# A change to a kernel

A Trainium2 kernel in Tile. Each change is traced through the code before it is run; then its result is given, and at the end why.

## The reference

~~~python
import math
import jax, jax.numpy as jnp
from jax import lax
import numpy as np
D_MODEL = 2048
BATCH = 1
SEQ = 512
DEPTH = 1
CHUNK = 64
Q_BLOCK = 128
EPS = 1e-6
A_WIDTH = D_MODEL // 2
A_HEAD_DIM = 128
A_HEADS = A_WIDTH // A_HEAD_DIM
B_WIDTH = D_MODEL // 2
B_HEADS = 8
B_VDIM = B_WIDTH // B_HEADS
B_QKDIM = B_VDIM // 2
SPLIT_SIZES = [A_WIDTH, A_WIDTH, A_WIDTH, A_WIDTH,
               B_WIDTH, B_WIDTH, B_WIDTH, B_WIDTH,
               D_MODEL, D_MODEL]
N_IN = sum(SPLIT_SIZES)
kernel_name = "hgrn2_diffattn_gated_hybrid"
def rms_norm(x, gain):
    xf = x.astype(jnp.float32)
    y = xf * lax.rsqrt(jnp.mean(xf * xf, axis=-1, keepdims=True) + EPS)
    return (y * gain.astype(jnp.float32)).astype(x.dtype)
def hgrn2_mixer(q, f_logit, inp, lb, out_gain):
    Bsz, T, _ = q.shape
    n = T // CHUNK
    f32 = jnp.float32
    z = f_logit.astype(f32)
    lbf = lb.astype(f32)
    q = jax.nn.silu(q.astype(f32))
    log_f = jnp.log(lbf + (1.0 - lbf) * jax.nn.sigmoid(z))
    k = (1.0 - lbf) * jax.nn.sigmoid(-z)
    v = inp.astype(f32)
    def split(t):
        return t.reshape(Bsz, n, CHUNK, A_HEADS, A_HEAD_DIM).transpose(1, 0, 3, 2, 4)
    causal = jnp.tril(jnp.ones((CHUNK, CHUNK), dtype=bool))
    def step(S, xs):
        qc, kc, vc, lfc = xs
        b = jnp.cumsum(lfc, axis=2)
        diff = b[:, :, :, None, :] - b[:, :, None, :, :]
        decay = jnp.where(causal[None, None, :, :, None],
                          jnp.exp(jnp.minimum(diff, 0.0)), 0.0)
        scores = jnp.einsum('bhtd,bhsd,bhtsd->bhts', qc, kc, decay)
        intra = jnp.einsum('bhts,bhsv->bhtv', scores, vc)
        inter = jnp.einsum('bhtd,bhdv->bhtv', qc * jnp.exp(b), S)
        b_last = b[:, :, -1:, :]
        k_dec = kc * jnp.exp(b_last - b)
        S_new = S * jnp.exp(b_last[:, :, 0, :, None]) + jnp.einsum('bhsd,bhsv->bhdv', k_dec, vc)
        return S_new, intra + inter
    S0 = jnp.zeros((Bsz, A_HEADS, A_HEAD_DIM, A_HEAD_DIM), f32)
    _, out = lax.scan(step, S0, (split(q), split(k), split(v), split(log_f)))
    out = out.transpose(1, 0, 3, 2, 4).reshape(Bsz, T, A_HEADS, A_HEAD_DIM)
    out = rms_norm(out, out_gain)
    return out.reshape(Bsz, T, A_WIDTH)
def diff_attention(q, k, v, q_gain, k_gain, lam_vecs, subln_gain, lambda_init):
    Bsz, T, _ = q.shape
    f32 = jnp.float32
    q = rms_norm(q.reshape(Bsz, T, B_HEADS, 2, B_QKDIM), q_gain).astype(f32)
    k = rms_norm(k.reshape(Bsz, T, B_HEADS, 2, B_QKDIM), k_gain).astype(f32)
    q = q.transpose(0, 2, 1, 3, 4)
    k = k.transpose(0, 2, 1, 3, 4)
    v = v.astype(f32).reshape(Bsz, T, B_HEADS, B_VDIM).transpose(0, 2, 1, 3)
    lv = lam_vecs.astype(f32)
    lam = (jnp.exp(jnp.sum(lv[0] * lv[1])) - jnp.exp(jnp.sum(lv[2] * lv[3])) + lambda_init)
    slopes = jnp.exp2(-8.0 * (jnp.arange(B_HEADS, dtype=f32) + 1.0) / B_HEADS)
    scale = B_QKDIM ** -0.5
    outs = []
    for blk in range(T // Q_BLOCK):
        q0 = blk * Q_BLOCK
        kend = q0 + Q_BLOCK
        qb = q[:, :, q0:kend]
        kb = k[:, :, :kend]
        s = jnp.einsum('bhqcd,bhkcd->bhcqk', qb, kb) * scale
        tq = q0 + jnp.arange(Q_BLOCK)
        tk = jnp.arange(kend)
        dist = jnp.abs(tq[:, None] - tk[None, :]).astype(f32)
        allowed = (tk[None, :] // CHUNK) <= (tq[:, None] // CHUNK)
        s = s - (slopes[:, None, None] * dist)[None, :, None]
        s = jnp.where(allowed[None, None, None], s, -jnp.inf)
        p = jax.nn.softmax(s, axis=-1)
        w = p[:, :, 0] - lam * p[:, :, 1]
        outs.append(jnp.einsum('bhqk,bhkv->bhqv', w, v[:, :, :kend]))
    o = jnp.concatenate(outs, axis=2)
    o = rms_norm(o, subln_gain) * (1.0 - lambda_init)
    return o.transpose(0, 2, 1, 3).reshape(Bsz, T, B_WIDTH)
def setup_inputs(seed: int = 0) -> dict:
    key = jax.random.key(seed)
    ks = jax.random.split(key, 12)
    f32 = jnp.float32
    nrm = lambda k, s, sc: jax.random.normal(k, s, f32) * sc
    return {
        "x": nrm(ks[0], (BATCH, SEQ, D_MODEL), 1.0),
        "norm_w": 1.0 + nrm(ks[1], (DEPTH, D_MODEL), 0.02),
        "w_in": nrm(ks[2], (DEPTH, D_MODEL, N_IN), D_MODEL ** -0.5),
        "a_lower_bound": nrm(ks[3], (DEPTH + 1, A_WIDTH), 0.1),
        "a_out_norm": 1.0 + nrm(ks[4], (DEPTH, A_HEAD_DIM), 0.02),
        "b_q_norm": 1.0 + nrm(ks[5], (DEPTH, B_QKDIM), 0.02),
        "b_k_norm": 1.0 + nrm(ks[6], (DEPTH, B_QKDIM), 0.02),
        "b_lambda": nrm(ks[7], (DEPTH, 4, B_QKDIM), 0.1),
        "b_subln": 1.0 + nrm(ks[8], (DEPTH, B_VDIM), 0.02),
        "w_branch_a": nrm(ks[9], (DEPTH, A_WIDTH, D_MODEL), A_WIDTH ** -0.5),
        "w_branch_b": nrm(ks[10], (DEPTH, B_WIDTH, D_MODEL), B_WIDTH ** -0.5),
        "w_out": nrm(ks[11], (DEPTH, D_MODEL, D_MODEL), D_MODEL ** -0.5),
    }
def reference(x, norm_w, w_in, a_lower_bound, a_out_norm, b_q_norm, b_k_norm,
              b_lambda, b_subln, w_branch_a, w_branch_b, w_out):
    split_idx = [int(v) for v in np.cumsum(SPLIT_SIZES)[:-1]]
    lb_all = jnp.cumsum(jax.nn.softmax(a_lower_bound.astype(jnp.float32), axis=0), axis=0)
    for l in range(DEPTH):
        h = rms_norm(x, norm_w[l])
        proj = jnp.einsum('btd,dn->btn', h, w_in[l])
        (a_q, a_f, a_i, a_g, b_q, b_k, b_v, b_g,
         gate_a, gate_b) = jnp.split(proj, split_idx, axis=-1)
        ya = hgrn2_mixer(a_q, a_f, a_i, lb_all[l], a_out_norm[l]).astype(x.dtype) * jax.nn.silu(a_g)
        lambda_init = 0.8 - 0.6 * math.exp(-0.3 * l)
        yb = diff_attention(b_q, b_k, b_v, b_q_norm[l], b_k_norm[l], b_lambda[l],
                            b_subln[l], lambda_init).astype(x.dtype) * jax.nn.silu(b_g)
        ya = jnp.einsum('btw,wd->btd', ya, w_branch_a[l])
        yb = jnp.einsum('btw,wd->btd', yb, w_branch_b[l])
        mixed = jax.nn.sigmoid(gate_a) * ya + jax.nn.sigmoid(gate_b) * yb
        x = x + jnp.einsum('btd,de->bte', mixed, w_out[l])
    return x
_drawn_inputs = setup_inputs
def setup_inputs(seed=0):
    import zlib
    import numpy as np
    out = dict(_drawn_inputs(seed))
    spreads = {}
    factors = {'norm_w': 4.162,
     'a_lower_bound': 8.0,
     'a_out_norm': 8.0,
     'b_q_norm': 8.0,
     'b_k_norm': 8.0,
     'b_subln': 8.0}
    for name, (base, spread) in spreads.items():
        noise = np.random.default_rng([zlib.crc32(name.encode()), seed]).standard_normal(out[name].shape)
        drawn = base * np.exp(spread * noise) if base else spread * noise
        out[name] = __import__('jax').numpy.asarray(drawn.astype(out[name].dtype))
    for name, factor in factors.items():
        out[name] = (out[name] * factor).astype(out[name].dtype)
    return out
~~~

## The kernel

This version passes the check below. Parts that the changes do not touch are left out, as marked.

~~~python
import math
from collections import deque
from contextlib import ExitStack
import concourse.bass as bass
import concourse.tile as tile
from concourse import mybir
from concourse.masks import make_identity
from concourse._compat import with_exitstack
F32 = mybir.dt.float32
F32R = mybir.dt.float32r
U8 = mybir.dt.uint8
AF = mybir.ActivationFunctionType
ALU = mybir.AluOpType
AX = mybir.AxisListType
P = 128
T = 512
NT = T // P
D = 2048
NK = D // P
WA = 1024
NWA = WA // P
HEADS = 8
QK = 64
EPS = 1e-6
LAM0 = 0.8 - 0.6 * math.exp(0.0)
BIG = 1e30
KC = 2
NSLOT = 49
NBIG = 24
PRIO = 3000
LEVELS = (2, 8, 32)
LEAD = 480
C_NW = 0
C_LB = 16
C_AG = 32
C_QG = 33
C_KG = 34
C_SG = 35
C_LAM = 36
N_SMALL = C_LAM + 4 * QK
class Slots:
    def __init__(self, pool, n, name="s", shape=(P, T)):
        self.pool, self.free, self.count, self.name, self.shape = pool, deque(range(n)), 0, name, shape
    def get(self, dt=F32, shape=None, ring=None):
        i = (self.free if ring is None else ring).popleft()
        self.count += 1
        t = self.pool.tile(list(shape or self.shape), dt, name=f"{self.name}{i}_{self.count}",
                           tag=f"{self.name}{i}")
        return t, i
    def put(self, *slots):
        for _, i in slots:
            self.free.append(i)
@with_exitstack
def hybrid_block(ctx: ExitStack, tc: tile.TileContext, xT, w_in, w_a, w_b, w_out,
                 smalls, cbase, cmask, outT):
    nc = tc.nc
    MUL, ADD, SUB = ALU.mult, ALU.add, ALU.subtract
    lead = ctx.enter_context(tc.tile_pool(name="lead", bufs=1))
    bpool = ctx.enter_context(tc.tile_pool(name="bpool", bufs=1))
    spool = ctx.enter_context(tc.tile_pool(name="spool", bufs=1))
    qmp = ctx.enter_context(tc.tile_pool(name="qmp", bufs=2))
    const = ctx.enter_context(tc.tile_pool(name="const", bufs=1))
    small = ctx.enter_context(tc.tile_pool(name="small", bufs=4))
    ps_acc = ctx.enter_context(tc.tile_pool(name="ps_acc", bufs=4, space=bass.MemoryType.PSUM))
    ps_mix = ctx.enter_context(tc.tile_pool(name="ps_mix", bufs=4, space=bass.MemoryType.PSUM))
    dram = ctx.enter_context(tc.tile_pool(name="dram", bufs=1, space=bass.MemoryType.DRAM))
    slots = Slots(spool, NSLOT)
    bigs = Slots(bpool, NBIG, "b", (P, 2, T))
    raws, his, los = deque((16, 17)), deque((18, 19, 20)), deque((21, 22, 23))
    def acc_tile():
        return ps_acc.tile([P, T], F32, name="acc", tag="acc")
    def mix_tile():
        return ps_mix.tile([P, T], F32, name="mix", tag="mix")
    sm = lead.tile([P, LEAD], F32, name="sm")
    nc.scalar.dma_start(out=sm[:, 0:C_LAM], in_=smalls[:, 0:C_LAM])
    ident = const.tile([P, P], F32, name="ident")
    make_identity(nc, ident)
    ones = const.tile([P, P], F32, name="ones")
    nc.vector.memset(ones, 1.0)
    mhalf = const.tile([P, 8], F32, name="mhalf")
    nc.vector.memset(mhalf, -0.5)
    warm = const.tile([P, 1], F32, name="warm")
    nc.scalar.activation(out=warm, in_=ones[:, 0:1], func=AF.Exp)
    ps0 = mix_tile()
    for i in range(14):
        nc.tensor.matmul(ps0[:, 0:P], lhsT=ones, rhs=ones, start=True, stop=True)
    masks_s = slots.get(U8, (P, 4, 384))
    masks = masks_s[0]
    def load_masks():
        for i in range(4):
            mi = slots.get(mybir.dt.int32)
            nc.sync.dma_start(out=mi[0][:, 0:384], in_=cmask[:, i, :])
            nc.gpsimd.tensor_copy(out=masks[:, i, :], in_=mi[0][:, 0:384])
            slots.put(mi)
    hs_hi = [bigs.get(F32R) for _ in range(NK // 2)]
    hs_lo = [bigs.get(F32R) for _ in range(NK // 2)]
    h_hi = [hs_hi[k // 2][0][:, k % 2, :] for k in range(NK)]
    h_lo = [hs_lo[k // 2][0][:, k % 2, :] for k in range(NK)]
    xacc_s = slots.get()
    xacc = xacc_s[0]
    rstd_t = const.tile([P, NT], F32, name="rstd_t")
    rstdB = const.tile([P, T], F32, name="rstdB")
    def load_h(k, xs):
        sq = slots.get()
        x_t = xs[0]
        nw = sm[:, C_NW + k:C_NW + k + 1]
        nc.scalar.activation(out=h_hi[k], in_=x_t, func=AF.Copy, scale=nw)
        nc.vector.scalar_tensor_tensor(out=h_lo[k], in0=x_t, scalar=nw, in1=h_hi[k].bitcast(F32),
                                       op0=MUL, op1=SUB)
        if k == 0:
            nc.scalar.activation(out=xacc, in_=x_t, func=AF.Square)
        else:
            nc.scalar.activation(out=sq[0], in_=x_t, func=AF.Square)
            nc.vector.tensor_tensor(out=xacc, in0=xacc, in1=sq[0], op=ADD)
        slots.put(xs, sq)
    def make_rstd():
        ps = mix_tile()
        for i in range(NT):
            nc.tensor.matmul(ps[:, i:i + 1], lhsT=xacc[:, i * P:(i + 1) * P], rhs=ones[:, 0:1],
                             start=True, stop=True)
        nc.vector.tensor_scalar(out=rstd_t, in0=ps[:, 0:NT], scalar1=1.0 / D, scalar2=EPS, op0=MUL, op1=ADD)
        nc.gpsimd.tensor_tensor(out=rstd_t, in0=rstd_t, in1=mhalf[:, 0:NT], op=ALU.pow)
        ps2 = mix_tile()
        dg = slots.get()
        for i in range(NT):
            nc.vector.tensor_scalar(out=dg[0][:, i * P:(i + 1) * P], in0=ident,
                                    scalar1=rstd_t[:, i:i + 1], scalar2=None, op0=MUL)
            nc.tensor.matmul(ps2[:, i * P:(i + 1) * P], lhsT=ones, rhs=dg[0][:, i * P:(i + 1) * P],
                             start=True, stop=True)
        nc.vector.tensor_copy(out=rstdB, in_=ps2)
        slots.put(dg, xacc_s)
    later, recent = [], []
    def gemm(wsrc, nk, a_hi, a_lo, stationary_w, evac, before=None, after=None, done=None, turn_at=1):
        accs = [acc_tile() for _ in range(4)]
        nb = nk // KC
        for kb in range(nb):
            if kb == turn_at:
                while later:
                    later.pop(0)()
            three = [bigs.get(ring=raws), bigs.get(F32R, ring=his), bigs.get(F32R, ring=los)]
            raw, whi, wlo = (t for t, _ in three)
            if before is not None:
                before(kb, wsrc(raw, kb))
            else:
                for dst, src in wsrc(raw, kb):
                    nc.sync.dma_start(out=dst, in_=src)
            with tc.high_priority(offset=PRIO):
                step = 1 if before is not None and kb == 0 else KC
                for c in range(0, KC, step):
                    cs = slice(c, c + step)
                    nc.scalar.activation(out=whi[:, cs, :], in_=raw[:, cs, :], func=AF.Copy)
                    nc.vector.tensor_tensor(out=wlo[:, cs, :], in0=raw[:, cs, :], in1=whi[:, cs, :].bitcast(F32),
                                            op=SUB)
# ... lines 154 to 156 left out
            for j in range(4):
                for c in range(KC):
                    k = kb * KC + c
                    js = slice(j * P, (j + 1) * P)
                    if stationary_w:
                        prods = ((whi[:, c, js], a_hi[k]), (whi[:, c, js], a_lo[k]), (wlo[:, c, js], a_hi[k]))
                    else:
                        prods = ((a_hi[k][:, js], whi[:, c, :]), (a_hi[k][:, js], wlo[:, c, :]),
                                 (a_lo[k][:, js], whi[:, c, :]))
# ... lines 166 to 171 left out
            for ring, (_, i) in zip((raws, his, los), three):
                ring.append(i)
            recent[:] = [whi[:, 0, :]]
            if done is not None:
                done(kb)
    def cols(w, c0):
        def src(raw, kb):
            rows = w[kb * KC * P:(kb + 1) * KC * P, c0:c0 + T].rearrange("(c p) n -> p c n", p=P)
            return [(raw, rows)]
        return src
    def two_cols(w, c0, c1):
        def src(raw, kb):
            r = []
            for i, c in enumerate((c0, c1)):
                rows = w[kb * KC * P:(kb + 1) * KC * P, c:c + T // 2].rearrange("(c p) n -> p c n", p=P)
                r.append((raw[:, :, i * (T // 2):(i + 1) * (T // 2)], rows))
            return r
        return src
    def evac_rows(tiles):
        def evac(j, acc):
            s = slots.get()
            nc.scalar.activation(out=s[0], in_=acc, func=AF.Copy, scale=rstd_t[:, j:j + 1])
            tiles.append(s)
        return evac
    def evac_cols(tiles):
        def evac(j, acc):
            s = slots.get()
            nc.vector.tensor_tensor(out=s[0], in0=acc, in1=rstdB, op=MUL)
            tiles.append(s)
        return evac
    def silu(aps):
        n = aps[0].shape[1]
        sg = [slots.get() for _ in aps]
        for a, g in zip(aps, sg):
            nc.scalar.activation(out=g[0][:, 0:n], in_=a, func=AF.Sigmoid)
        for a, g in zip(aps, sg):
            nc.vector.tensor_tensor(out=a, in0=a, in1=g[0][:, 0:n], op=MUL)
        slots.put(*sg)
    def finish(o, gates, gain, rz, dest):
        sq = slots.get()
        ss = small.tile([P, NT], F32, name="ss", tag="ss")
        rr = small.tile([P, NT], F32, name="rr", tag="rr")
        nc.scalar.activation(out=sq[0], in_=o, func=AF.Square)
        nc.vector.tensor_reduce(out=ss, in_=sq[0].rearrange("p (i v) -> p i v", i=NT), axis=AX.X, op=ADD)
        if rz is None:
            nc.vector.tensor_scalar(out=ss, in0=ss, scalar1=1.0 / P, scalar2=EPS, op0=MUL, op1=ADD)
            nc.gpsimd.tensor_tensor(out=rr, in0=ss, in1=mhalf[:, 0:NT], op=ALU.pow)
        else:
            nc.vector.tensor_tensor(out=ss, in0=ss, in1=rz, op=MUL)
            nc.vector.tensor_tensor(out=ss, in0=ss, in1=rz, op=MUL)
            nc.vector.tensor_scalar(out=ss, in0=ss, scalar1=1.0 / P, scalar2=EPS, op0=MUL, op1=ADD)
            nc.gpsimd.tensor_tensor(out=rr, in0=ss, in1=mhalf[:, 0:NT], op=ALU.pow)
            nc.vector.tensor_tensor(out=rr, in0=rr, in1=rz, op=MUL)
        y = sq[0]
        for i in range(NT):
            nc.vector.scalar_tensor_tensor(out=y[:, i * P:(i + 1) * P], in0=o[:, i * P:(i + 1) * P],
                                           scalar=rr[:, i:i + 1], in1=gates[i],
                                           op0=MUL, op1=MUL)
        def turn():
            yt = mix_tile()
            for i in range(NT):
                nc.tensor.transpose(yt[:, i * P:(i + 1) * P], y[:, i * P:(i + 1) * P], ident)
            slots.put(sq)
            yh, yl = slots.get(F32R), slots.get(F32R)
            nc.scalar.activation(out=yh[0], in_=yt, func=AF.Copy, scale=gain)
            nc.vector.scalar_tensor_tensor(out=yl[0], in0=yt, scalar=gain, in1=yh[0].bitcast(F32), op0=MUL, op1=SUB)
            for n, y_t in enumerate((yh, yl)):
                nc.sync.dma_start(out=y_d[dest[0], n, dest[1]], in_=y_t[0].bitcast(F32))
            slots.put(yh, yl)
        later.append(turn)
    scores_s = [slots.get(F32, (P, NT, P)) for _ in range(2)]
    for s, _ in scores_s:
        nc.gpsimd.memset(s, 0.0)
    def mix_a(head, q, sp, sn, vg, hh, dest):
        sc = scores_s[head % 2][0]
        k = sn[0]
        nc.vector.tensor_scalar(out=k, in0=k, scalar1=omlb[:, head:head + 1], scalar2=None, op0=MUL)
        pf = sp[0]
        nc.scalar.activation(out=pf, in_=pf, func=AF.Ln, scale=omlb[:, head:head + 1], bias=lb[:, head:head + 1])
        nc.vector.tensor_scalar(out=pf, in0=pf, scalar1=0.0, scalar2=None, op0=ALU.min)
        S = slots.get()
# ... lines 253 to 255 left out
        qm = qmp.tile([P, 2 * T // 4 * 3], F32, name="qm", tag="qm")
        qv = q[0].rearrange("p (g m) -> p g m", m=2)
        mv = qm.rearrange("p (g m) -> p g m", m=3)
        nc.scalar.activation(out=sv[:, :, 1], in_=pv[:, :, 1], func=AF.Exp)
        nc.gpsimd.tensor_copy(out=mv[:, :, 0:2], in_=qv)
        nc.vector.tensor_tensor(out=mv[:, :, 2], in0=qv[:, :, 1], in1=sv[:, :, 1], op=MUL)
        def scores(level, kt, qm):
            c = (1,) + LEVELS
            c = c[level]
            for half in range(2):
# ... lines 266 to 272 left out
                if level == 0:
                    parts = ((0, 2, 0), (1, 2, 2))
                    w = 3
                    n = 2
                else:
                    parts = ((c, 4 * c, 0), (2 * c, 4 * c, 3 * c), (3 * c, 4 * c, 5 * c))
                    w = 6 * c
# ... lines 280 to 288 left out
        nc.gpsimd.tensor_copy(out=sv[:, :, 0], in_=pv[:, :, 1])
        nc.vector.tensor_tensor(out=pv[:, :, 1], in0=pv[:, :, 1], in1=pv[:, :, 0], op=ADD)
        def double(c):
            p4 = pf.rearrange("p (g m c) -> p g m c", m=2, c=c)
            s4 = sf.rearrange("p (g m c) -> p g m c", m=2, c=c)
            n = T // (2 * c)
            nc.vector.tensor_tensor(out=s4[:, :, 0, :], in0=s4[:, :, 0, :],
                                    in1=p4[:, :, 1, c - 1:c].broadcast_to([P, n, c]), op=ADD)
            nc.vector.tensor_tensor(out=p4[:, :, 1, :], in0=p4[:, :, 1, :],
                                    in1=p4[:, :, 0, c - 1:c].broadcast_to([P, n, c]), op=ADD)
        for level, c in enumerate(LEVELS):
            G = T // (4 * c)
            kt, et = slots.get(), slots.get()
            qm = qmp.tile([P, 2 * T // 4 * 3], F32, name="qm", tag="qm")
            nc.scalar.activation(out=kt[0], in_=sf, func=AF.Exp)
            p4 = pf.rearrange("p (g m) -> p g m", m=4 * c)
            e = et[0][:, 0:384].rearrange("p (g m) -> p g m", m=3 * c)
            nc.scalar.activation(out=e, in_=p4[:, :, c:4 * c], func=AF.Exp)
            nc.vector.tensor_tensor(out=kt[0], in0=kt[0], in1=k, op=MUL)
            q4 = q[0].rearrange("p (g m) -> p g m", m=4 * c)
# ... lines 309 to 316 left out
            scores(level + 1, kt[0], qm)
            slots.put(kt, et)
            double(c)
            double(2 * c)
        kd, qe = slots.get(), slots.get()
        nc.scalar.activation(out=kd[0], in_=sf, func=AF.Exp)
        nc.scalar.activation(out=qe[0], in_=pf, func=AF.Exp)
        dec = small.tile([P, NT], F32, name="dec", tag="dec")
        nc.vector.tensor_copy(out=dec, in_=qe[0].rearrange("p (i t) -> p i t", i=NT)[:, :, P - 1])
# ... lines 326 to 339 left out
        for i in range(1, NT - 1):
            nc.vector.scalar_tensor_tensor(out=st[0][:, i * P:(i + 1) * P], in0=st[0][:, (i - 1) * P:i * P],
                                           scalar=dec[:, i:i + 1], in1=psu[:, i * P:(i + 1) * P],
                                           op0=MUL, op1=ADD)
        o = mix_tile()
        for i in range(NT):
# ... lines 346 to 348 left out
            if i > 0:
                nc.tensor.matmul(oi, lhsT=qe[0][:, i * P:(i + 1) * P], rhs=st[0][:, (i - 1) * P:i * P],
                                 start=False, stop=True)
        slots.put(S, kd, qe, kdT, st, q, sp, sn)
        finish(o, [v[0][:, 256 + hh * P:256 + (hh + 1) * P] for v in vg], ga, None, dest)
    def proj_a(p, first):
        c = p * 256
        qz, vg = [], []
        before = after = None
        if first:
            xs = [slots.get() for _ in range(NK)]
            def load_x(k):
                nc.sync.dma_start(out=xs[k][0], in_=xT[k * P:(k + 1) * P, :])
            def before(kb, wsrc):
                for k in range(3 * kb - 1, min(3 * kb + 2, NK)) if kb else ():
                    load_x(k)
                for c in range(KC):
                    k = kb * KC + c
                    if kb == 0:
                        load_x(c)
                    for dst, src in wsrc:
                        nc.sync.dma_start(out=dst[:, c], in_=src[:, c])
                    load_h(k, xs[k])
            after = make_rstd
        gemm(two_cols(w_in, c, WA + c), NK, h_hi, h_lo, True, evac_cols(qz), before, after)
        if first:
            load_masks()
        gemm(two_cols(w_in, 2 * WA + c, 3 * WA + c), NK, h_hi, h_lo, False, evac_rows(vg))
        silu([t[0] for t in qz[0:2]])
        sp = [slots.get(), slots.get()]
        for i in range(2):
            nc.scalar.activation(out=sp[i][0], in_=qz[2 + i][0], func=AF.Sigmoid)
            nc.scalar.activation(out=qz[2 + i][0], in_=qz[2 + i][0], func=AF.Sigmoid, scale=-1.0)
        silu([t[0][:, 256:512] for t in vg])
        return qz[0:2], sp, qz[2:4], vg
    def proj_b(head, done=None):
        tiles = []
        def src(raw, kb):
            rows = w_in[kb * KC * P:(kb + 1) * KC * P, 4 * WA:8 * WA].rearrange("(c p) (s n) -> p c s n", p=P, s=4)
            return [(raw[:, c, :].rearrange("p (s n) -> p s n", s=4), rows[:, c, :, head * P:(head + 1) * P])
                    for c in range(KC)]
        gemm(src, NK, h_hi, h_lo, False, evac_rows(tiles), turn_at=3 if head > 3 else 1, done=done)
        for s in tiles:
            sq = slots.get()
            ss = small.tile([P, 4], F32, name="qs", tag="qs")
            rr = small.tile([P, 4], F32, name="qr", tag="qr")
            nc.scalar.activation(out=sq[0][:, 0:256], in_=s[0][:, 0:256], func=AF.Square)
            nc.vector.tensor_reduce(out=ss, in_=sq[0][:, 0:256].rearrange("p (g d) -> p g d", d=QK), axis=AX.X, op=ADD)
            nc.vector.tensor_scalar(out=ss, in0=ss, scalar1=1.0 / QK, scalar2=EPS, op0=MUL, op1=ADD)
            nc.gpsimd.tensor_tensor(out=rr, in0=ss, in1=mhalf[:, 0:4], op=ALU.pow)
            sv = s[0][:, 0:256].rearrange("p (g d) -> p g d", d=QK)
            nc.vector.tensor_tensor(out=sv, in0=sv, in1=rr.rearrange("p (g o) -> p g o", o=1).broadcast_to([P, 4, QK]),
                                    op=MUL)
            slots.put(sq)
        silu([s[0][:, 384:512] for s in tiles])
        return tiles
    def mix_b(head, tiles, bias, dest):
        halves = (slice(0, QK), slice(QK, P))
        st, lows = [], []
        for part, gain in ((0, gq), (1, gk)):
# ... lines 409 to 413 left out
            for c in range(2):
                cs, other = halves[c], halves[1 - c]
                hi, l = two[c][0], lo[c][0]
                nc.scalar.activation(out=hi[cs, :], in_=ps[cs, :], func=AF.Copy, scale=gain[cs, :])
                nc.vector.scalar_tensor_tensor(out=l[cs, :], in0=ps[cs, :], scalar=gain[cs, :],
                                               in1=hi[cs, :].bitcast(F32), op0=MUL, op1=SUB)
                if part == 0:
                    nc.scalar.dma_start(out=hi[other, :].bitcast(F32), in_=l[cs, :].bitcast(F32))
                else:
                    nc.scalar.dma_start(out=hi[other, :].bitcast(F32), in_=hi[cs, :].bitcast(F32))
                    nc.scalar.dma_start(out=l[other, :].bitcast(F32), in_=l[cs, :].bitcast(F32))
            st.append(two)
            lows.append(lo)
        slots.put(*lows[0])
        q2, k2, kl2 = st[0], st[1], lows[1]
        nc.gpsimd.tensor_scalar(out=bias, in0=base, scalar1=2.0 ** -(head + 1), scalar2=None, op0=MUL)
        mn = small.tile([P, 2 * NT], F32, name="mn", tag="mn")
        z = small.tile([P, 2 * NT], F32, name="z", tag="z")
        rz = small.tile([P, NT], F32, name="rz", tag="rz")
        probs, wTs = [None] * NT, [None] * NT
        def scores(i):
# ... lines 435 to 438 left out
            f = small.tile([P, 2], F32, name="f", tag="f")
            ps = None
            for c in range(2):
                if c == 0 or nm > 2 * P:
                    ps = mix_tile()
                pc = ps[:, 2 * P:4 * P] if c == 1 and nm == 2 * P else ps[:, 0:nm]
                ts = slice(i * P, (i + 1) * P)
                nc.tensor.matmul(pc, lhsT=q2[c][0][:, ts], rhs=k2[c][0][:, 0:nm], start=True, stop=False)
                nc.tensor.matmul(pc, lhsT=q2[c][0][:, ts], rhs=kl2[c][0][:, 0:nm], start=False, stop=True)
                e = 2 * i + c
                nc.vector.tensor_tensor_reduce(out=pr[c][0][:, 0:n], in0=pc[:, 0:n], in1=bias[:, T - n:T],
                                               scale=1.0, scalar=3.0e38, op0=ADD, op1=ALU.min,
                                               accum_out=mn[:, e:e + 1])
                nc.scalar.activation(out=pr[c][0][:, 0:n], in_=pr[c][0][:, 0:n], func=AF.Exp, scale=-1.0,
                                     bias=mn[:, e:e + 1], accum_out=z[:, e:e + 1])
            nc.vector.reciprocal(out=f[:, 0:1], in_=z[:, 2 * i + 1:2 * i + 2])
# ... lines 455 to 458 left out
            nc.vector.scalar_tensor_tensor(out=w[:, 0:n], in0=pr[1][0][:, 0:n], scalar=f[:, 1:2], in1=w[:, 0:n],
                                           op0=MUL, op1=ADD)
        def transposes(i):
            n = (i + 1) * P
            w = probs[i][0][0]
            pt = mix_tile()
            for j in range(i + 1):
                nc.tensor.transpose(pt[:, j * P:(j + 1) * P], w[:, j * P:(j + 1) * P], ident)
            wTs[i] = slots.get()
            nc.scalar.copy(out=wTs[i][0][:, 0:n], in_=pt[:, 0:n])
            slots.put(*probs[i])
        def values(i, o):
            for j in range(i + 1):
                nc.tensor.matmul(o[:, i * P:(i + 1) * P], lhsT=wTs[i][0][:, j * P:(j + 1) * P],
                                 rhs=tiles[j][0][:, 256:384], start=(j == 0), stop=(j == i))
            slots.put(wTs[i])
        scores(0)
        scores(1)
# ... lines 477 to 482 left out
        for i in range(NT):
            if i == 2:
                transposes(3)
            values(i, o)
        slots.put(*q2, *k2, *kl2)
        finish(o, [t[0][:, 384:512] for t in tiles], gb, rz, dest)
    H = T // 2
    lh, rh = slice(0, H), slice(H, T)
    NS = NK // 2
    tt = nc.vector.tensor_tensor
    ORDER = (1, 5, 6, 2, 7, 3, 4)
    BANK = {1: "a", 6: "a", 7: "a", 4: "a", 5: "c", 3: "c", 2: "b"}
    def split(x, out):
        nc.scalar.activation(out=out[..., lh], in_=x, func=AF.Copy)
        tt(out=out[..., rh], in0=x, in1=out[..., lh].bitcast(F32), op=SUB)
    def halves_of(a, b, outs):
# ... lines 499 to 506 left out
        tt(out=v[0][:, lh], in0=a1, in1=a2, op=SUB)
        tt(out=v[0][:, rh], in0=w[:, lh], in1=u[0][:, rh], op=ADD)
        if "v" in outs:
            split(v[0].rearrange("p (c n) -> p c n", c=2), outs["v"])
        else:
            split(v[0][:, lh], outs[7])
            split(v[0][:, rh], outs[3])
        split(w[:, rh], outs[4])
        slots.put(a, b, u, v)
    def halved(items, A, dual, preloaded=(), last_steps=0, with_loads=False, states=()):
        loaded, states = list(preloaded), dict(states)
        def load():
            i, (name, half, right) = quarters_left.popleft()
            w, c0, c1, begin, _ = items[i]
            if i == len(loaded):
                loaded.append({})
                if with_loads:
                    states[i] = begin()
            loaded[i][name] = load_quarter(w, half, c1 if right else c0)
        quarters_left = deque((i, q) for i in range(len(loaded), len(items))
                              for q in (("11", 0, 0), ("12", 0, 1), ("22", 1, 1), ("21", 1, 0)))
        every = tuple(range(NS))
        segs = []
        for i in range(len(items)):
            for g, p in ((i, 1), (i - 1, 7), (i, 5), (i, 2), (i - 1, 4), (i, 6), (i, 3)):
                if g < 0:
                    continue
                if i == 0 and last_steps and p in (5, 2):
                    segs.append((g, p, every[:-last_steps]))
                    if p == 2:
                        segs += [(g, 5, every[-last_steps:]), (g, 2, every[-last_steps:])]
                else:
                    segs.append((g, p, every))
        if not last_steps:
            segs.pop()
            segs.pop()
            segs += [(len(items) - 1, p, every) for p in (6, 7, 3, 4)]
        else:
            segs += [(len(items) - 1, p, every) for p in (7, 4)]
        seq = [(i, p) for i, p, ks in segs if ks[0] == 0]
        parts = {}
        def convert(i, p):
            r = loaded[i]
            xh, xl = bigs.get(F32R, (P, NS, P), ring=his), bigs.get(F32R, (P, NS, P), ring=los)
            def plus(x, y):
                tt(out=r[x][0], in0=r[x][0], in1=r[y][0], op=ADD)
            if p == 5:
                plus("11", "12")
            elif p == 6:
                plus("11", "22")
            x = r[{1: "11", 5: "11", 6: "11", 2: "21", 7: "12", 3: "22", 4: "11"}[p]][0]
            nc.scalar.activation(out=xh[0], in_=x, func=AF.Copy)
            tt(out=xl[0], in0=x, in1=xh[0].bitcast(F32), op=SUB)
            done.add((i, p))
            if p == 5:
                plus("12", "22")
            elif p in (2, 6) and {(i, 2), (i, 6)} <= done:
                plus("11", "21")
            for name in {7: ("12",), 3: ("22",), 4: ("11", "21")}.get(p, ()):
                raws.append(r[name][1])
            parts[i, p] = (xh, xl)
        done = set()
        ps = {}
        for i, p, ks in segs:
            if p == ORDER[0]:
                if i not in states:
                    states[i] = items[i][3]()
                at = i
            while raws and quarters_left and quarters_left[0][0] <= at + 1:
                load()
            if ks[0] == 0:
                q = seq.index((i, p))
                while his and len(parts) < min(q + (3 if q == 0 else 4), len(seq)):
                    convert(*seq[len(parts)])
            xh, xl = parts[i, p]
            first = p in (1, 5, 2)
            if first and ks[0] == 0:
                ps[i, BANK[p]] = mix_tile() if p == 2 else acc_tile()
            acc = ps[i, BANK[p]]
            prods = []
            for k in ks:
                t = A[k][p]
                wh, wl = xh[0][:, k, :], xl[0][:, k, :]
                if dual:
                    prods += [(0, wh, t, acc), (1, wl, t[:, lh], acc[:, lh])]
                else:
                    prods += [(0, wh, t[:, lh], acc[:, lh]), (0, wh, t[:, rh], acc[:, lh]), (0, wl, t[:, lh], acc[:, lh])]
            prods.sort(key=lambda x: x[0])
            for n, (_, l, r, o) in enumerate(prods):
                nc.tensor.matmul(o, lhsT=l, rhs=r, start=(first and ks[0] == 0 and n == 0),
                                 stop=(ks[-1] == NS - 1 and n == len(prods) - 1), skip_group_check=True)
            if ks[-1] != NS - 1:
                continue
            his.append(xh[1])
            los.append(xl[1])
            items[i][4](p, acc, states[i])
    def load_quarter(w, half, c, ring=None):
        t = bigs.get(F32, (P, NS, P), ring=raws if ring is None else ring)
        rows = w[half * NS * P:(half + 1) * NS * P, c:c + P].rearrange("(c p) n -> p c n", p=P)
        nc.sync.dma_start(out=t[0], in_=rows)
        return t
    A = [{} for _ in range(NS)]
    kept = {}
    def stage_in(k):
        ab = []
        for kk in (k, k + NS):
            x = slots.get()
            nc.sync.dma_start(out=x[0], in_=xT[kk * P:(kk + 1) * P, :])
            ab.append(x)
        return ab
    def stage(k, ab):
        for kk, x in zip((k, k + NS), ab):
            nc.vector.scalar_tensor_tensor(out=x[0], in0=x[0], scalar=sm[:, C_NW + kk:C_NW + kk + 1], in1=rstdB,
                                           op0=MUL, op1=MUL)
        ts = {p: slots.get(F32R) for p in ORDER}
        outs = {p: t[0] for p, t in ts.items()}
        split(ab[0][0][:, lh], outs[1])
        for _ in halves_of(*ab, outs):
            pass
        for p in ORDER:
            if p in STAY:
                A[k][p] = outs[p]
                kept[k, p] = ts[p]
            else:
                nc.sync.dma_start(out=hs_d[k, p - 1], in_=outs[p].bitcast(F32))
                slots.put(ts[p])
    STAY = (1, 5)
    hs_d = dram.tile([NS, 7, P, T], F32, name="hs_d")
    z_d = dram.tile([NK, P, T], F32, name="z_d")
    g_d = dram.tile([2, NK, P, T], F32, name="g_d")
    y_d = dram.tile([2, 2, NWA, P, T], F32, name="y_d")
    def mixers_a(p, st):
        q, sp, sn, vg = st
        for hh in range(2):
            mix_a(2 * p + hh, q[hh], sp[hh], sn[hh], vg, hh, (0, 2 * p + hh))
        slots.put(*vg)
    def head_b(head, tiles):
        mix_b(head, tiles, bias, (1, head))
        slots.put(*tiles)
    st = proj_a(0, True)
    nc.sync.dma_start(out=sm[:, C_LAM:N_SMALL], in_=smalls[:, C_LAM:N_SMALL])
    lb = const.tile([P, HEADS], F32, name="lb")
    omlb = const.tile([P, HEADS], F32, name="omlb")
    alb = sm[:, C_LB:C_LB + 16]
    mx = const.tile([P, HEADS], F32, name="mx")
    ee = const.tile([P, 2 * HEADS], F32, name="ee")
# ... lines 653 to 660 left out
    nlam = const.tile([P, 1], F32, name="nlam")
    lv = const.tile([P, 2, QK], F32, name="lv")
    ls = const.tile([P, 2], F32, name="ls")
# ... lines 664 to 669 left out
    gq = const.tile([P, 1], F32, name="gq")
    nc.vector.tensor_scalar(out=gq, in0=sm[:, C_QG:C_QG + 1], scalar1=-(QK ** -0.5), scalar2=None, op0=MUL)
    gk = sm[:, C_KG:C_KG + 1]
    gb = const.tile([P, 1], F32, name="gb")
# ... lines 674 to 676 left out
    for p in range(1, 4):
        mixers_a(p, proj_a(p, False))
    slots.put(masks_s, *scores_s)
    t0 = proj_b(0)
    base = qmp.tile([P, T], F32, name="base", tag="qm")
    bias = qmp.tile([P, T], F32, name="bias", tag="qm")
# ... lines 683 to 687 left out
    def released(kb):
        free = deque((hs_hi[kb][1], hs_lo[kb][1]))
        if kb % 2:
            v_ring.extend(free)
            return
        for n in range(2):
            ya[n][kb // 2] = t = bigs.get(F32R, ring=free)
            for c in range(2):
                nc.sync.dma_start(out=t[0][:, c, :].bitcast(F32), in_=y_d[0, n, kb + c])
    staged = []
    for head in range(1, HEADS):
        for k, ab in staged:
            stage(k, ab)
        staged = [(k, stage_in(k)) for k in (2 * head - 4, 2 * head - 3)] if 2 <= head < 6 else []
        head_b(head, proj_b(head, released if head == HEADS - 1 else None))
    def behind(tile_ap, other):
        nc.vector.tensor_copy(out=tile_ap[0:1, 0:2], in_=other[0:1, 0:2])
    def numbers(g):
        return (2 * g, 2 * g + 1, NS + 2 * g, NS + 2 * g + 1)
    def fetch(k, p, other=None):
        kept[k, p] = t = slots.get(F32R)
        A[k][p] = t[0]
        if other is not None:
            behind(t[0], other)
        nc.sync.dma_start(out=t[0].bitcast(F32), in_=hs_d[k, p - 1])
    def fetch_v(k, other):
        t = bigs.get(F32R, ring=v_ring)
        vs.append(t)
        behind(t[0][:, 0, :], other)
        for c, p in enumerate((7, 3)):
            A[k][p] = t[0][:, c, :]
            nc.sync.dma_start(out=t[0][:, c, :].bitcast(F32), in_=hs_d[k, p - 1])
    vs, raws2 = [], deque()
    def freed_by(tiles, quarters, w, c0):
        def done(kb):
            raws2.extend((tiles[0][kb][1], tiles[1][kb][1]))
            if kb < 2:
                for name, half, c in (("11", 0, 0), ("12", 0, 1), ("22", 1, 1), ("21", 1, 0))[2 * kb:2 * kb + 2]:
                    quarters[name] = load_quarter(w, half, c0 + c * D // 2, raws2)
        return done
    def to_halves():
        his.append(raws.popleft())
        los.append(raws.popleft())
        raws.extend(raws2)
        raws2.clear()
    quarters = {}
    for g in range(4):
        def keep_z(j, acc):
            z = slots.get()
            nc.scalar.copy(out=z[0], in_=acc)
            nc.sync.dma_start(out=z_d[numbers(g)[j]], in_=z[0])
            slots.put(z)
        def along(kb):
            for k in (2 * kb, 2 * kb + 1):
                if g == 0 and k % 2 == 0:
                    fetch_v(kb, recent[0])
                elif g == 1:
                    fetch(k, 6, recent[0])
                    if k % 2:
                        fetch_v(4 + kb, recent[0])
                elif g == 2:
                    fetch(k, 2, recent[0])
                    fetch(k, 4, recent[0])
            if g == 3:
                freed_by(ya, quarters, w_in, 8 * WA)(kb)
        gemm(two_cols(w_a, g * H, D // 2 + g * H), NWA, each(ya[0]), each(ya[1]), True, keep_z, done=along,
             turn_at=1 if g > 1 else None)
    to_halves()
    def keep_gate(which, n, g):
        nc.sync.dma_start(out=g_d[which, n], in_=g[0])
        slots.put(g)
    def add_halves(out, x):
        tt(out=out, in0=x[:, lh], in1=x[:, rh], op=ADD)
    def three_slots():
        return [slots.get() for _ in range(3)]
    def gate_dual(which, n):
        def gated(t, e):
            nc.scalar.activation(out=t[0], in_=t[0], func=AF.Sigmoid)
            if which == 0:
                z = st_z[e]
                tt(out=t[0], in0=t[0], in1=z[0], op=MUL)
                slots.put(z)
            keep_gate(which, e, t)
        def right(st):
            add_halves(st[2][0][:, rh], st[1][0])
            slots.put(st[1])
            gated(st[2], NS + n)
        st_z, seen = {}, set()
        def emit(p, acc, st):
            x, y, z = (t[0] for t in st)
            seen.add(p)
            if p in (1, 5, 6):
                nc.scalar.copy(out={1: x, 5: y, 6: z}[p], in_=acc)
            elif p == 2:
                tt(out=x, in0=acc, in1=x, op=ADD)
                add_halves(x[:, lh], x)
            elif p == 7:
                tt(out=y, in0=y, in1=acc, op=SUB)
                if 3 in seen:
                    right(st)
            elif p == 3:
                tt(out=z, in0=acc, in1=z, op=SUB)
                add_halves(z[:, lh], z)
                if 7 in seen:
                    right(st)
                if which == 0:
                    for e in (NS + n, n):
                        st_z[e] = t = slots.get()
                        nc.sync.dma_start(out=t[0], in_=z_d[e])
            else:
                nc.scalar.copy(out=x[:, rh], in_=acc[:, lh])
                tt(out=x[:, rh], in0=acc[:, rh], in1=x[:, rh], op=ADD)
                gated(st[0], n)
        return emit
    items = []
    for which, n in [(w, n) for w in range(2) for n in range(NS)]:
        c0 = 8 * WA + which * D + n * P
        items.append((w_in, c0, c0 + D // 2, three_slots, gate_dual(which, n)))
    halved(items, A, True, [quarters])
    slots.put(*kept.values())
    raws.extend((his.popleft(), los.popleft()))
    yb = [[None] * (NWA // 2) for _ in range(2)]
# ... lines 810 to 814 left out
    def load_gates(g, other=None):
        r = []
        for which in (1, 0):
            for n in numbers(g):
                t = slots.get()
                if other is not None:
                    behind(t[0], other)
                nc.sync.dma_start(out=t[0], in_=g_d[which, n])
                r.append(t)
        return r[:4], r[4:]
    A2 = [{} for _ in range(NS)]
    def emit_b(j, n, acc, gates, ms):
        t, m = gates[j], ms[j]
        tt(out=t[0], in0=acc, in1=t[0], op=MUL)
        tt(out=t[0], in0=m[0], in1=t[0], op=ADD)
        slots.put(m)
        k = n % NS
        if j < 2:
            y = slots.get(F32R)
            A2[k][1] = y[0]
            split(t[0][:, lh], y[0])
        else:
            outs = {}
            for p in (5, 2, 6, 4):
                outs[p] = A2[k][p] = slots.get(F32R)[0]
            outs["v"] = v = bigs.get(F32R, ring=v_ring)[0]
            for c, p in enumerate((7, 3)):
                A2[k][p] = v[:, c, :]
            rest.append(halves_of(gates[j - 2], t, outs))
            next(rest[-1])
            if j == 3:
# ... lines 846 to 850 left out
    def rows_of(n):
        def begin():
            if n == 0:
                rs = [(qmp.tile([P, T], F32, name="row", tag="qm"), None) for _ in range(2)]
            else:
                rs = [slots.get(), slots.get()]
            for r, e in zip(rs, (n, NS + n)):
                nc.sync.dma_start(out=r[0], in_=xT[e * P:(e + 1) * P, :])
            return rs
        return begin
    def out_plain(n):
# ... lines 862 to 875 left out
    items = [(w_out, n * P, D // 2 + n * P, rows_of(n), out_plain(n)) for n in range(NS)]
# ... lines 877 to 882 left out
        def merge(j, acc):
            emit_b(j, numbers(g)[j], acc, gates, ms)
            if j == 0 and g < 3:
                ahead.append(load_gates(g + 1, gates[0][0]))
# ... lines 887 to 891 left out
    halved(items, A2, False, [quarters], last_steps=2, with_loads=True, states={0: first_rows})
# ... lines 893 to 914 left out
def kernel(**inputs):
# ... lines 916 to 921 left out
    def column(v):
        return _np.ascontiguousarray(v.reshape(-1, P).T)
# ... lines 924 to 939 left out
    for name, v in ins.items():
        v = _np.ascontiguousarray(v)
        arrays[f"in_{name}_dram"] = v
        args.append(nc.dram_tensor(f"in_{name}_dram", v.shape, _mybir.dt.from_np(v.dtype), kind="ExternalInput").ap())
    args.append(nc.dram_tensor("out_0_dram", (D, T), F32, kind="ExternalOutput").ap())
# ... lines 945 to 949 left out
~~~

## The check

Each version is built for the chip and then run in the instruction-level simulator with its race detector on. The run must end, and the outputs must be finite and agree with the reference within bounds. A version can fail by a data race, a semaphore race, a deadlock, NaN or inf, wrong values, a read of memory that it has not written, or a refusal by the build. The simulator fills memory that was never written with NaN and refuses most reads of bytes that still belong to an earlier tile. Tile gives a tile its slot at its first write; tiles of one tag take their slots in the order in which the code first writes them, while other ready work may be reordered; a deadlock over slots is found when the kernel is built.

## Change 1, to the kernel above

~~~diff
--- before.py
+++ after.py
@@ -203,7 +203,7 @@
         n = aps[0].shape[1]
         sg = [slots.get() for _ in aps]
         for a, g in zip(aps, sg):
-            nc.scalar.activation(out=g[0][:, 0:n], in_=a, func=AF.Sigmoid)
+            nc.scalar.activation(out=g[0][:, 0:n], in_=a, func=AF.Silu)
         for a, g in zip(aps, sg):
             nc.vector.tensor_tensor(out=a, in0=a, in1=g[0][:, 0:n], op=MUL)
         slots.put(*sg)
@@ -377,7 +377,7 @@
         silu([t[0] for t in qz[0:2]])
         sp = [slots.get(), slots.get()]
         for i in range(2):
-            nc.scalar.activation(out=sp[i][0], in_=qz[2 + i][0], func=AF.Sigmoid)
+            nc.scalar.activation(out=sp[i][0], in_=qz[2 + i][0], func=AF.Silu)
             nc.scalar.activation(out=qz[2 + i][0], in_=qz[2 + i][0], func=AF.Sigmoid, scale=-1.0)
         silu([t[0][:, 256:512] for t in vg])
         return qz[0:2], sp, qz[2:4], vg
@@ -762,7 +762,7 @@
         return [slots.get() for _ in range(3)]
     def gate_dual(which, n):
         def gated(t, e):
-            nc.scalar.activation(out=t[0], in_=t[0], func=AF.Sigmoid)
+            nc.scalar.activation(out=t[0], in_=t[0], func=AF.Silu)
             if which == 0:
                 z = st_z[e]
                 tt(out=t[0], in0=t[0], in1=z[0], op=MUL)
~~~

### Trace

1. The hunks, in order.
 - Hunk 1, in `silu`: the activation into `g[0][:, 0:n]` uses `AF.Silu` in place of `AF.Sigmoid`. Slots, width n and dtype stay.
 - Hunk 2, in `proj_a`: `sp[i][0]`, read from `qz[2 + i][0]`, becomes Silu. The next line, with scale -1.0, stays Sigmoid.
 - Hunk 3, in `gated`: `t[0]` gets Silu in place.
 - No tag, semaphore, PSUM bank, shape or index changes.

2. Is the new function legal for its engine? The Trainium skill (ScalarE: Activation LUTs) lists `Silu` beside `Sigmoid` among the functions of ACTIVATE, with the same operands, and says the back end places a table load before each activation that needs one. All operands are F32 in SBUF, as before. The cost may be extra table switches, which is speed. This gives no ground for a refusal.

3. Does any ordering change? Each changed line reads and writes exactly the same access patterns on the same engine. In `silu`, g is written by ScalarE and then read by `tensor_tensor(out=a, in0=a, in1=g...)`. Tile derives that wait from the same tile accesses as before. `slots.put(*sg)` still follows. Races, slot cycles and unwritten reads therefore have no new source.

4. Values from hunk 1. Before, a became a * sigmoid(a), the reference's silu. Now g = a * sigmoid(a), so a becomes a * a * sigmoid(a). For a = 2 the correct value is 1.762 and the new one is 3.523. For a = -2 the correct value is -0.238 and the new one is +0.477. This reaches q through `silu([t[0] for t in qz[0:2]])`, the a gates through `silu([t[0][:, 256:512] for t in vg])`, and the b gates through `silu([s[0][:, 384:512] for s in tiles])`. The later `mix_a` and `finish` lines multiply by these and do not undo the extra factor. The results are finite but wrong.

5. Values from hunk 2. The first call is `st = proj_a(0, True)`, and sp is consumed in `mix_a` by `nc.scalar.activation(out=pf, in_=pf, func=AF.Ln, scale=omlb[...], bias=lb[...])`. The reference takes log(lb + (1-lb) * sigmoid(z)), whose argument lies between lb and 1. With Silu the argument is lb + (1-lb) * z * sigmoid(z). Silu's minimum is about -0.278, near z = -1.28. Can the argument go below zero? It does where lb < 0.278 * (1 - lb), that is lb < about 0.218.

6. Does lb reach so low? The lines that fill lb (653 to 660) are left out; the kernel passes, so lb must hold the reference's value. With DEPTH = 1 there are two rows, and lb = sigmoid(a0 - a1). The rows are drawn with deviation 0.1 and multiplied by 8, so the difference has deviation about 1.13. lb < 0.218 needs a difference below about -1.28, which holds for roughly 13 percent of 1024 channels, about 130. For a difference of -2.2, lb is 0.10, and 0.10 + 0.90 * (-0.278) = -0.15.

7. Does z come near -1.28? The factor 4.162 on `norm_w` and weights of deviation D_MODEL ** -0.5 give z a deviation of about 4.2. Over 512 times per channel, the span from -2 to -0.7 holds about a tenth of the samples, some fifty per channel. Thousands of Ln inputs are therefore negative, and the real logarithm of a negative number is NaN.

8. Is the NaN closed by the line `op0=ALU.min` with scalar1=0.0? That clamp is right for positive logs: silu(z) = 8 makes Ln positive and it becomes 0. For a NaN operand the Trainium skill does not say which value min returns. Even if the clamp replaced it, the Ln output already held NaN on the way. If it propagates, the doubling adds spread it along time through `in1=p4[:, :, 0, c - 1:c].broadcast_to(...)`, then through `AF.Exp` into kt, qe and dec, and through matmuls over the head's 128 channels into o.

9. Hunk 3: `gated` gives x * sigmoid(x) where the reference has sigmoid(gate_a) and sigmoid(gate_b). At x = 4 that is 3.93 in place of 0.98. The stored g_d values are finite and wrong, later than step 7's place.

10. Weighing. Nothing in ordering or space changes. Wrong finite values are certain from hunks 1 and 3. The Ln of negative arguments is also certain with these inputs and sits in the first mixer, ahead of any output comparison. The forecast is NaN, with finite wrong values as the alternative should the clamp swallow it unnoticed.

Verdict before the run: it produces NaN or inf (chance of passing: 1 in 100).

### Result

The version produced NaN or inf.

~~~text
NonfiniteError: dt.float32@s5_52_822_set:[[512, 128], [1, 512]]_acted has 1195 nan elements, 1.82342529296875%
~~~

## Trying a fix

Steps 5 to 7 found it: counting slots.get calls makes s5_52 likely sp[0], whose Ln output in `mix_a` holds the 1195 NaNs, 1.82 percent of 128 by 512. sp and gates need Sigmoid; `silu` keeps Silu but must copy, not multiply (steps 4 and 9).

~~~diff
--- before.py
+++ after.py
@@ -206,5 +206,5 @@
             nc.scalar.activation(out=g[0][:, 0:n], in_=a, func=AF.Silu)
         for a, g in zip(aps, sg):
-            nc.vector.tensor_tensor(out=a, in0=a, in1=g[0][:, 0:n], op=MUL)
+            nc.vector.tensor_copy(out=a, in_=g[0][:, 0:n])
         slots.put(*sg)
     def finish(o, gates, gain, rz, dest):
@@ -378,5 +378,5 @@
         sp = [slots.get(), slots.get()]
         for i in range(2):
-            nc.scalar.activation(out=sp[i][0], in_=qz[2 + i][0], func=AF.Silu)
+            nc.scalar.activation(out=sp[i][0], in_=qz[2 + i][0], func=AF.Sigmoid)
             nc.scalar.activation(out=qz[2 + i][0], in_=qz[2 + i][0], func=AF.Sigmoid, scale=-1.0)
         silu([t[0][:, 256:512] for t in vg])
@@ -763,5 +763,5 @@
     def gate_dual(which, n):
         def gated(t, e):
-            nc.scalar.activation(out=t[0], in_=t[0], func=AF.Silu)
+            nc.scalar.activation(out=t[0], in_=t[0], func=AF.Sigmoid)
             if which == 0:
                 z = st_z[e]
~~~

With Sigmoid in sp the Ln argument stays between lb and 1, so no NaN arises there. The helper now yields Silu once, through the same temporary slots in the same order, so slot counts and waits stay as they were. The two gates match the reference again. The remaining risk is the accuracy of the Silu function in the simulator and extra table loads, both of which look small. Chance of passing: 93 in 100.

The patched version passed the check.

The run confirms that the three edits together pass; it tested no hunk alone, and the patched version was not run on a chip. The patch cures the fault and adds no order. It gives up Silu in `sp` and `gated`, and keeps it in `silu`, where the activation could write `a` itself without the copy; no run tried that. The naming of sp[0] rests on the left-out lines of `gemm` calling `evac` four times and, in the first `gemm`, `after` once (`make_rstd`, which takes `dg`), and taking no other slot.

## Why change 1 failed

The rule is arithmetic: the real logarithm needs a positive argument. Before the change Sigmoid supplied one, since lb + (1 - lb) * sigmoid(z) lies between lb and 1, with lb between 0 and 1. The fault in `silu` has its own rule: where x * sigmoid(x) is wanted, an activation that already multiplies by its input must not be multiplied by it again. In `gated` the reference wants the plain sigmoid, so Silu brings in a factor there too. A chip would be harmed too, because the code computes another function.

The trace in hindsight. The forecast was right. Steps 5 to 7 decided it and hold. Their estimate of about 130 channels with some fifty samples each is near 1.2 percent of 1024 * 512, the same order as the share of NaN measured in one tile of head 0. Step 8's question, what the `ALU.min` clamp makes of a NaN, was not answered by the run: the NaN was reported in a tile marked `_acted`, which points to the activation, ahead of the clamp. The spread through later tiles did not come to run. Step 6 took lb from the reference, since the lines that fill it are left out. The wrong finite values of steps 4 and 9 never showed in a run; the patched version removes them together with the NaN.

To carry over. When an activation function feeding a logarithm is swapped, compute the new function's range, put its minimum through the scale and bias with the test's real spread, and see whether the argument can go negative.
